# A change to a kernel

A Trainium2 kernel in Tile. Each change is traced through the code before it is run; then its result is given, and at the end why.

## The inputs

From the reference program:

~~~python
D_MODEL = 1024
BATCH = 1
SEQ = 512
DEPTH = 2
HEAD_DIM = 64
ROPE_THETA = 10000.0
EPS = 1e-6
NEG = -1e30
D_FF = 4 * D_MODEL
N_MEM = 256
MEM_HEADS = 4
NSA_HEADS = 12
NSA_KV_HEADS = 3
NSA_GQA = NSA_HEADS // NSA_KV_HEADS
CMP_BLOCK = 32
CMP_STRIDE = 16
CMP_HIDDEN = 256
SEL_BLOCK = 64
SEL_TOPK = 16
WINDOW = 512
NSA_Q_BLOCK = 32
SEL_FORCE = 1e9
DIL_PATTERNS = ((128, 1), (512, 4), (2048, 16))
N_DIL_GROUPS = 3
DIL_SLOTS = 8
DIL_Q_BLOCK = 64
N_A_LAYERS = DEPTH // 2
N_B_LAYERS = DEPTH - N_A_LAYERS
MEM_W = MEM_HEADS * HEAD_DIM
A_Q = NSA_HEADS * HEAD_DIM
A_KV = NSA_KV_HEADS * HEAD_DIM
A_GATES = 3 * NSA_HEADS
A_IN = A_Q + 6 * A_KV + MEM_W + A_GATES
A_OUT = A_Q + MEM_W
A_SPLITS = (A_Q, A_Q + A_KV, A_Q + 2 * A_KV, A_Q + 3 * A_KV, A_Q + 4 * A_KV, A_Q + 5 * A_KV, A_Q + 6 * A_KV, A_Q + 6 * A_KV + MEM_W)
B_Q = N_DIL_GROUPS * DIL_SLOTS * HEAD_DIM
B_IN = B_Q + MEM_W
B_OUT = DIL_SLOTS * HEAD_DIM + MEM_W
SHARED_KV = 2 * DIL_SLOTS * HEAD_DIM
~~~

The reference program's inputs, by name, type and shape:

~~~text
x: float32 [1, 512, 1024]
mem: float32 [1, 256, 1024]
attn_norm: float32 [2, 1024]
mlp_norm: float32 [2, 1024]
w_up: float32 [2, 1024, 4096]
w_down: float32 [2, 4096, 1024]
mem_norm: float32 [2, 1024]
w_mem_kv: float32 [2, 1024, 512]
mem_q_norm: float32 [2, 64]
mem_k_norm: float32 [2, 64]
a_w_in: float32 [1, 1024, 2212]
a_w_out: float32 [1, 1024, 1024]
a_q_norm: float32 [1, 64]
a_k_norm: float32 [1, 3, 64]
a_cmp_pos: float32 [1, 2, 32, 64]
a_cmp_w1: float32 [1, 2, 2048, 256]
a_cmp_b1: float32 [1, 2, 256]
a_cmp_w2: float32 [1, 2, 256, 64]
a_cmp_b2: float32 [1, 2, 64]
kv_norm: float32 [1024]
w_kv_shared: float32 [1024, 1024]
kv_k_norm: float32 [64]
b_w_in: float32 [1, 1024, 1792]
b_w_out: float32 [1, 768, 1024]
b_q_norm: float32 [1, 3, 64]
~~~

## The kernel

This version passes the check below. Parts that the changes do not touch are left out, as marked.

~~~python
from contextlib import ExitStack
import numpy as np
import concourse.bass as bass
import concourse.tile as tile
from concourse import mybir
F32 = mybir.dt.float32
F32R = mybir.dt.float32r
AF = mybir.ActivationFunctionType
ALU = mybir.AluOpType
AX = mybir.AxisListType
P = 128
D = 1024
S = 512
NB = 4
KT = 8
HD = 64
EPS = 1e-6
NMEM = 256
NEGM = -1e30
GV = ["attn0", "mlp0", "kv", "attn1", "mlp1", "mem0", "mem1"]
GR = ["aq", "ak1", "ak2", "ak0", "mq0", "mk0", "mq1", "mk1", "kk", "bq0", "bq1", "bq2", "b2k", "b2v"]
def bcast(ap, dim, n):
    a = [list(x) for x in ap.ap]
    a.insert(dim, [0, n])
    return bass.AP(tensor=ap.tensor, offset=ap.offset, ap=a)
def kpair(ki, hl):
    return ki[:, hl : hl + 2, :].rearrange("p t d -> p (t d)")
class K:
    def __init__(self, ctx, tc, ins, out):
# ... lines 30 to 50 stand in the diff
        nc = self.nc
        p = t.shape[0]
        shp = list(t.shape)
        ln = self.t("sm", shp)
        y0 = self.t("sm", shp)
        a = self.t("sm", shp)
        nc.scalar.activation(ln, t, AF.Ln)
        nc.scalar.activation(y0, ln, AF.Exp, scale=-0.5)
        nc.vector.tensor_tensor(out=a, in0=y0, in1=y0, op=ALU.mult)
        nc.vector.scalar_tensor_tensor(out=a, in0=a, scalar=-0.5, in1=t, op0=ALU.mult, op1=ALU.mult)
        nc.vector.scalar_tensor_tensor(out=out, in0=a, scalar=1.5, in1=y0, op0=ALU.add, op1=ALU.mult)
    def wload(self, src, lo="v"):
        nc = self.nc
        n = src.shape[-1]
        st = self.t("st", [P, n])
        nc.sync.dma_start(st, src)
        w = self.t("w", [P, 2, n], F32R)
        nc.scalar.activation(w[:, 0, :], st, AF.Copy)
        e = nc.vector if lo == "v" else nc.gpsimd
        e.tensor_tensor(out=w[:, 1, :], in0=st, in1=w[:, 0, :], op=ALU.subtract)
        return w
    def mm3(self, ps, lh, rh, start, stop):
        mm = self.nc.tensor.matmul
        mm(ps, lh[0], rh[0], start=start, stop=False)
        mm(ps, lh[0], rh[1], start=False, stop=False)
        mm(ps, lh[1], rh[0], start=False, stop=stop)
    def gcol(self, gname):
        g = self.t("gcur", [P, HD])
        self.nc.gpsimd.dma_start(g[:, 0:KT], self.ins["gv"][GV.index(gname)])
        return g
# ... lines 81 to 83 left out
        self.nc.gpsimd.dma_start(g, bass.AP(tensor=src.tensor, offset=src.offset, ap=[[0, P], [1, n * HD]]))
        return g
    def part(self, dst, src, g):
        nc = self.nc
        nc.scalar.activation(dst[:, 0], src, AF.Copy, scale=g)
        nc.vector.scalar_tensor_tensor(
            out=dst[:, 1], in0=src, scalar=g, in1=dst[:, 0], op0=ALU.mult, op1=ALU.subtract
        )
    def xg(self, x, gname):
        g = self.gcol(gname)
        out = []
        for k in range(KT):
            a = self.t("act", [P, 2, S], F32R)
            self.part(a, x[k], g[:, k : k + 1])
            out.append(a)
        return out
    def split(self, dst, src, hi="a"):
        nc = self.nc
        if hi == "a":
            nc.scalar.activation(dst[:, 0], src, AF.Copy)
# ... lines 104 to 129 stand in the diff
        nc.gpsimd.dma_start(self.cs, ins["cs"])
        self.ccm = self.c("ccm", [P, NB, 32])
        nc.gpsimd.dma_start(self.ccm, ins["ccm"])
        self.zc = self.c("zc", [P, 1])
        nc.gpsimd.dma_start(self.zc, ins["zc"])
        self.idr = self.c("idr", [P, P], F32R)
        nc.vector.tensor_copy(self.idr, self.idf)
        self.onr = self.c("onr", [P, P], F32R)
        o = self.t("tmp", [P, P])
        nc.vector.memset(o, 1.0)
        nc.vector.tensor_copy(self.onr, o)
        self.bm0 = self.c("bm0", [P, 256], F32R)
        self.bm12 = self.c("bm12", [P, 2, P], F32R)
# ... lines 143 to 148 left out
    def stats_bcast(self, want):
        nc = self.nc
        ps = self.ps(self.pO, [P, S])
        for k in range(KT):
            q = self.t("raw", [P, S])
            nc.scalar.activation(q, self.x[k], AF.Square)
            s = self.t("act", [P, 2, S], F32R)
            nc.vector.tensor_copy(s[:, 0, :], q)
            nc.gpsimd.tensor_tensor(out=s[:, 1, :], in0=q, in1=s[:, 0, :], op=ALU.subtract)
            nc.tensor.matmul(ps, self.onr, s[:, 0, :], start=k == 0, stop=False)
            nc.tensor.matmul(ps, self.onr, s[:, 1, :], start=False, stop=k == KT - 1)
        t = self.t("raw", [P, S])
        nc.vector.tensor_scalar(out=t, in0=ps, scalar1=1.0 / D, scalar2=EPS, op0=ALU.mult, op1=ALU.add)
        if want == "R2":
            r2 = self.t("raw", [P, S])
            nc.vector.reciprocal(out=r2, in_=t)
            return r2
        pt = self.ps(self.pT, [P, NB, 32])
        for b in range(NB):
            nc.tensor.transpose(pt[:, b, :], t[0:32, b * P : (b + 1) * P], self.idf[0:32, 0:32])
        return self.rcols(pt[:, :, 0])
# ... lines 170 to 179 left out
    def stats_rows(self, src, n):
# ... lines 181 to 183 left out
        for b in range(n):
            st = self.t("st", [P, D])
# ... lines 186 to 189 left out
    def normf(self, raw, nh, e, post=None):
# ... lines 191 to 201 left out
    def rope(self, G, cs):
        e = self.nc.gpsimd
        p, nh, _ = G.shape
        B = self.t("tmp", [p, nh, HD])
        h4 = lambda a: a.rearrange("p h (t d) -> p h t d", t=2)
        cb = lambda j: bcast(bcast(cs[:, j, :], 1, 2), 1, nh)
# ... lines 208 to 211 left out
    def mem_kv(self, l):
        nc, ins = self.nc, self.ins
        r, e = self.stats_rows(ins["mem"], 2)
        g = self.gcol(f"mem{l}")
        tiles = []
        for j in range(2):
            st = self.t("st", [P, 4, NMEM])
            nc.sync.dma_start(st, ins["memT"][j])
            for jj in range(2):
                a = self.t("act", [P, 2, 2, NMEM], F32R)
                for q in range(2):
                    k = j * 4 + jj * 2 + q
                    self.part(a[:, :, q, :], st[:, jj * 2 + q, :], g[:, k : k + 1])
                tiles.append(a)
        kf = self.t("memf", [P, 2, 2, 256])
        def evac(b, ps):
            nc.scalar.activation(kf[:, b, 1, :], ps[:, 256:512], AF.Copy, scale=r[:, b : b + 1])
            f = self.normf(ps[:, 0:256], 4, e[:, b : b + 1])
            nc.vector.tensor_tensor(
                out=kf[:, b, 0, :].rearrange("p (h d) -> p h d", d=HD),
                in0=ps[:, 0:256].rearrange("p (h d) -> p h d", d=HD), in1=bcast(f, 2, HD), op=ALU.mult,
            )
        stat = lambda k, b: [tiles[k // 2][:, h, k % 2, b * P : (b + 1) * P] for h in (0, 1)]
        self.proj(None, ins["w_mem"][l], 512, evac, blocks=2, stat=stat)
        return kf
    def mem_attn(self, l, kf, xg, wsrc, e):
        nc = self.nc
        q4 = [self.t("q4", [P, 2, S], F32R) for _ in range(2)]
        gq = self.grow(f"mq{l}")
        nc.vector.tensor_scalar(out=gq, in0=gq, scalar1=HD**-0.5, scalar2=None, op0=ALU.mult)
        def evac(b, ps):
            f = self.normf(ps, 4, e[:, b : b + 1])
            G = self.t("tmp", [P, 4, HD])
            nc.vector.tensor_tensor(
                out=G, in0=ps.rearrange("p (h d) -> p h d", d=HD), in1=bcast(gq[:, 0], 1, 4), op=ALU.mult
            )
            blk = slice(b * P, (b + 1) * P)
            self.q_out(G, f, [q4[0][:, :, blk], q4[1][:, :, blk]])
        self.proj(xg, wsrc, 256, evac, per=4)
        gk = self.grow(f"mk{l}", tag="gcur")
        kk = [self.t("k4", [P, 4, NMEM], F32R) for _ in range(2)]
        for b in range(2):
# ... lines 254 to 257 left out
            ki = self.t("qki", [P, 4, 3, HD], F32R)
# ... lines 259 to 265 left out
        for pr in range(2):
            O = self.ps(self.pO, [P, S])
            pTs = []
            for hp in range(2):
                h = pr * 2 + hp
                pT = self.t("pt4", [P, 2, S])
                for ih in range(2):
                    Sp = self.ps(self.pS, [P, 2, NMEM])
# ... lines 274 to 280 left out
                    p, sm = self.soft(Sp, 2, NMEM)
# ... lines 282 to 298 left out
            oT = self.t("act", [P, 2, S], F32R)
            self.split(oT, O)
            outs.append(oT)
        return outs
    def ksplit(self, ki, src):
        nc = self.nc
        nc.vector.tensor_copy(ki[:, :, 0, :], src)
        nc.vector.tensor_copy(ki[:, :, 2, :], src)
        nc.vector.tensor_tensor(out=ki[:, :, 1, :], in0=src, in1=ki[:, :, 0, :], op=ALU.subtract)
    def soft(self, Sp, nb, n):
        nc = self.nc
# ... lines 310 to 316 stand in the diff
    def pscale(self, p, c):
        self.nc.gpsimd.tensor_scalar(out=p, in0=p, scalar1=c, scalar2=1.0, op0=ALU.mult, op1=ALU.mult)
    def evT(self, dst, src):
        self.n += 1
        if self.n % 2:
            self.nc.vector.tensor_copy(dst, src)
        else:
            self.nc.scalar.activation(dst, src, AF.Copy)
    def q_out(self, t, f, dsts):
# ... lines 326 to 332 left out
        for j in range(0, nq, 4):
            n = min(4, nq - j)
            pt = self.ps(self.pT, [P, n, P])
            for h in range(n):
                nc.tensor.transpose(pt[:, h, :].bitcast(F32R), qi[:, j + h].rearrange("p t d -> p (t d)"), self.idr)
            for h in range(0, n, 2):
                d = dsts[(j + h) // 2]
                if callable(d):
                    d(pt[:, h : h + 2, :])
                else:
# ... lines 343 to 356 stand in the diff
        for b in range(NB):
            t = raw0[b]
            nc.vector.tensor_scalar(
                out=gt[:, b, :], in0=t[:, 384:420], scalar1=nr[:, b : b + 1], scalar2=80.0, op0=ALU.mult, op1=ALU.min
            )
            nc.scalar.activation(gt[:, b, :], gt[:, b, :], AF.Exp)
# ... lines 363 to 381 stand in the diff
        nc.gpsimd.dma_start(csc, ins["csc"])
        kc2s = [self.t("w", [P, 3 * S + 16]) for _ in range(2)]
        for kc2 in kc2s:
            nc.vector.memset(kc2[:, 3 * S - 1 :], 0.0)
        for j in range(3):
            pt = self.ps(self.pT, [P, S])
            for b in range(NB):
                nc.tensor.transpose(pt[:, b * P : (b + 1) * P], raw0[b][:, j * P : (j + 1) * P], self.idf)
# ... lines 390 to 395 left out
        for which in range(2):
            kc2 = kc2s[which]
            ps = self.ps(self.pacc, [96, 256])
            ws = [self.wload(ins["w_c1"][which, j]) for j in range(4)]
            for j in range(4):
                tbf = self.t("tmp", [P, 4, 96])
                src = bass.AP(
                    tensor=kc2.tensor, offset=kc2[:, 8 * j :].offset,
                    ap=[list(kc2.ap[0]), [2, 4], [S, 3], [16, 32]],
                )
                pj = pos[:, which, 4 * j : 4 * j + 4]
                nc.vector.tensor_tensor(
# ... lines 408 to 414 stand in the diff
                        ps, [tb[:, h, i, :] for h in (0, 1)],
                        [ws[j][:, h, i * 256 : (i + 1) * 256] for h in (0, 1)],
                        j == 0 and i == 0, j == 3 and i == 3,
                    )
            b1 = self.t("tmp", [96, 256])
            src = ins["b_c1"]
            nc.gpsimd.dma_start(b1, bass.AP(tensor=src.tensor, offset=src.offset + 256 * which, ap=[[0, 96], [1, 256]]))
            u = self.t("raw", [96, 256])
            nc.vector.tensor_tensor(out=u, in0=ps, in1=b1, op=ALU.add)
# ... lines 424 to 442 left out
            if which == 0:
# ... lines 444 to 449 left out
                G = self.t("tmp", [96, 1, HD])
# ... lines 451 to 454 left out
                ki = self.t("ki", [96, 1, 3, HD], F32R)
                self.ksplit(ki, G)
                pt = self.ps(self.pT, [P, 2, 96])
                for hl in (0, 1):
                    nc.tensor.transpose(pt[:, hl, :].bitcast(F32R), kpair(ki[:, 0], hl), self.idr[0:96, 0:96])
                nc.vector.tensor_copy(KC, pt)
            else:
# ... lines 462 to 477 stand in the diff
        v = self.t("x", [P, NB, 2, HD])
        gn = self.grow("aq", 3)
        nc.vector.tensor_scalar(out=gn[:, 0], in0=gn[:, 0], scalar1=HD**-0.5, scalar2=None, op0=ALU.mult)
        def evac(b, ps):
            nc.scalar.activation(v[:, b].rearrange("p a d -> p (a d)"), ps[:, 384:512], AF.Copy, scale=r[:, b : b + 1])
            f = self.normf(ps[:, 0:384], 6, e[:, b : b + 1])
            h6 = ps[:, 0:384].rearrange("p (h d) -> p h d", d=HD)
            t = self.t("tmp", [P, 6, HD])
            nc.vector.tensor_tensor(out=t[:, 0:4], in0=h6[:, 0:4], in1=bcast(gn[:, 0], 1, 4), op=ALU.mult)
            nc.vector.tensor_tensor(out=t[:, 4:6], in0=h6[:, 4:6], in1=gn[:, 1:3], op=ALU.mult)
            self.rope(t, self.cs[:, b])
            blk = slice(b * P, (b + 1) * P)
            self.q_out(t, f, [q4[0][:, :, blk], q4[1][:, :, blk]])
            ki = self.t("ki", [P, 2, 3, HD], F32R)
            self.ksplit(ki, t[:, 4:6])
            pt = self.ps(self.pT, [P, 2, 2, P])
            for hl in (0, 1):
                for br in (0, 1):
# ... lines 496 to 503 stand in the diff
            for h in range(4):
                for hl in (0, 1):
                    nc.tensor.matmul(
                        Sc[:, h, :], q4[h // 2][:, h % 2, i * P : (i + 1) * P], KC[:, hl, g * 32 : (g + 1) * 32],
                        start=hl == 0, stop=hl == 1,
                    )
            s = self.t("tmp", [P, 4, 32])
            nc.vector.tensor_tensor(out=s, in0=Sc, in1=bcast(self.ccm[:, i, :], 1, 4), op=ALU.add)
# ... lines 512 to 518 left out
            gc = gt[:, i, :].rearrange("p (h b) -> p h b", b=3)[:, 4 * g : 4 * g + 4, 0]
            if i == 0:
                nc.vector.scalar_tensor_tensor(out=z, in0=z, scalar=self.zc, in1=gc, op0=ALU.mult, op1=ALU.mult)
            else:
                nc.vector.tensor_tensor(out=z, in0=z, in1=gc, op=ALU.mult)
            nc.gpsimd.tensor_tensor(out=s, in0=s, in1=bcast(z, 2, 32), op=ALU.mult)
            nc.tensor.transpose(pc[:, i * P : (i + 1) * P], s.rearrange("p h c -> p (h c)"), self.idf)
        nc.vector.tensor_copy(pcT, pc)
# ... lines 527 to 533 stand in the diff
                nj = 2 * half + 2
                for br in range(2):
                    for j in range(nj):
                        o = P if j == nj - 1 else 0
# ... lines 538 to 546 stand in the diff
        return outs
    def half_a(self, g, h, q, kk, half, gt):
        nc = self.nc
        if half == 0:
            t = self.t("pt4", [P, 2, 2, 256])
            out = [t[:, 0], t[:, 1]]
        else:
            out = [self.t("pt4", [P, 4, 256]) for _ in range(2)]
        for ii in range(2):
            i = half * 2 + ii
            n = (i + 1) * P
            blk = slice(i * P, (i + 1) * P)
            sm = self.t("sm2", [P, 2])
            if i <= 1:
                Sp = self.ps(self.pS, [P, 2, n])
# ... lines 562 to 564 left out
                Sb = [Sp[:, 0, :], Sp[:, 1, :]]
                nm = self.t("sm", [P, 2])
                nc.vector.tensor_reduce(out=nm, in_=Sp, axis=AX.X, op=ALU.max, negate=True)
                nms = [nm[:, 0:1], nm[:, 1:2]]
            else:
                Sb, nms = [], []
                for br in range(2):
                    Sp = self.ps(self.pS, [P, n])
                    for hl in (0, 1):
                        nc.tensor.matmul(Sp, q[:, blk], kk[hl][:, br, 0:n], start=hl == 0, stop=False)
                    nc.tensor.matmul(Sp[:, blk], self.idr, self.cm, start=False, stop=True)
                    nm = self.t("sm", [P, 1])
# ... lines 577 to 667 stand in the diff
                rw = ps[:, hf * 256 : (hf + 1) * 256]
                f = self.normf(rw, 4, e[:, b : b + 1])
                kh = kt[:, hf * 4 : hf * 4 + 4]
                nc.vector.tensor_tensor(
                    out=kh, in0=rw.rearrange("p (h d) -> p h d", d=HD), in1=bcast(gk[:, 0], 1, 4), op=ALU.mult
# ... lines 673 to 687 stand in the diff
        nc.vector.tensor_scalar(out=gq, in0=gq, scalar1=HD**-0.5, scalar2=None, op0=ALU.mult)
        def evac(b, ps):
            f = self.normf(ps, 6, e[:, b : b + 1])
            t = self.t("tmp", [P, 6, HD])
            nc.vector.tensor_tensor(
                out=t.rearrange("p (g s) d -> p g s d", s=2), in0=ps.rearrange("p (g s d) -> p g s d", s=2, d=HD),
                in1=bcast(gq, 2, 2), op=ALU.mult,
# ... lines 695 to 707 stand in the diff
            ki = self.t("ki", [P, 2, 3, HD], F32R)
            self.ksplit(ki, kn[b][:, 2 * sp : 2 * sp + 2, :])
            pt = self.ps(self.pT, [P, 2, 2, P])
            for s in range(2):
                for hl in (0, 1):
# ... lines 713 to 728 stand in the diff
        O1 = self.ps(self.pO, [P, S])
# ... lines 730 to 787 stand in the diff
            for s in range(2):
                nc.tensor.matmul(
                    O0[s * 64 : s * 64 + 64, j * P : j * P + n], vn[:, j, s * HD : (s + 1) * HD], pT0[s][:, j, 0:n],
                    start=j == 0, stop=j == NB - 1,
                )
        for r in range(4):
            for s in range(2):
                nc.tensor.matmul(
                    O1[s * 64 : s * 64 + 64, r * P : (r + 1) * P], vp[:, r, s * HD : (s + 1) * HD], pT1[s][:, r, :],
                    start=True, stop=True,
                )
        pt = self.ps(self.pT, [4, S])
# ... lines 800 to 806 stand in the diff
        s0 = self.t("stt", [P, NB, 4])
        nc.vector.tensor_copy(s0, pt)
        m = self.t("sm", [P, NB, 2])
        nc.vector.tensor_tensor(out=m, in0=s0[:, :, 0:2], in1=st1[:, :, 0:2], op=ALU.min)
        ee = self.t("sm", [P, 2, NB, 2])
        nc.vector.tensor_tensor(out=ee[:, 0], in0=m, in1=s0[:, :, 0:2], op=ALU.subtract)
        nc.vector.tensor_tensor(out=ee[:, 1], in0=m, in1=st1[:, :, 0:2], op=ALU.subtract)
        nc.scalar.activation(ee, ee, AF.Exp)
# ... lines 815 to 824 left out
        pt = self.ps(self.pT, [8, S])
# ... lines 826 to 829 left out
        rows = self.t("raw", [8, S], F32R)
        nc.vector.tensor_copy(rows, pt)
        acc = self.t("raw", [P, S])
        for w_, O in enumerate((O0, O1)):
            pc = self.ps(self.pT, [P, S])
            nc.tensor.matmul(pc, self.sel[:, w_, :], rows, start=True, stop=True)
            cb = self.t("raw", [P, S])
# ... lines 837 to 855 stand in the diff
        k = K(ctx, tc, ins, out)
        nc = tc.nc
        xd = k.dram.tile([KT, P, S], F32, name="xd")
        k.setup()
        k.layer_a()
        if stop != "a":
            k.mlp(0, xd)
# ... lines 863 to 869 left out
def constants():
    c = {}
    c["ident"] = np.eye(P, dtype=np.float32)
    q, kk = np.arange(P)[:, None], np.arange(P)[None, :]
    neg = lambda ok: np.where(ok, 0.0, NEGM).astype(np.float32)
    caus = neg(kk <= q)
    t = np.arange(S).reshape(NB, P).T[:, :, None]
    blk = np.arange(32)[None, None, :]
# ... lines 878 to 888 stand in the diff
            for s in range(2):
                sel[part * 4 + w * 2 + s, w, s * 64 : s * 64 + 64] = 1.0
    c["sel"] = sel
    inv = (10000.0 ** (-np.arange(32) / 32.0)).astype(np.float32)
    def cs(pos):
        ang = (pos.astype(np.float32)[:, None] * inv[None, :]).astype(np.float32).astype(np.float64)
        return np.stack([np.cos(ang), np.sin(ang)], axis=1).astype(np.float32)
    c["cs"] = np.ascontiguousarray(cs(np.arange(S)).reshape(NB, P, 2, 32).transpose(1, 0, 2, 3))
    c["csc"] = np.tile(cs(np.arange(32) * 16 + 31), (3, 1, 1))
    return c
def layout(inp):
# ... lines 900 to 908 left out
    gv = [a["attn_norm"][0], a["mlp_norm"][0], a["kv_norm"], a["attn_norm"][1], a["mlp_norm"][1],
# ... lines 910 to 922 left out
    q, kc, vc, ks, vs, kw, vw, qm, gl = np.split(wa, np.cumsum([768, 192, 192, 192, 192, 192, 192, 256])[:], axis=1)
    o["w_a0"] = ktiles(np.concatenate([kc, vc, gl], axis=1), 2)
# ... lines 925 to 929 left out
    o["w_am"] = ktiles(qm, 4)
    o["w_ao"] = mtiles(a["a_w_out"][0])
# ... lines 932 to 937 left out
    o["w_kv"] = np.stack([ktiles(wk[:, :512], 2), ktiles(wk[:, 512:], 2)])
    wb = a["b_w_in"][0]
    wq = wb[:, :1536].reshape(D, 3, 4, 2, HD)
    o["w_bq"] = np.stack([ktiles(ca(wq[:, :, s]).reshape(D, 384), 2) for s in range(4)])
    o["w_bm"] = ktiles(ca(wb[:, 1536:]), 4)
    o["w_bo"] = mtiles(a["b_w_out"][0])
# ... lines 944 to 953 left out
    ins = {
        k: nc.dram_tensor(f"in_{k}_dram", v.shape, mybir.dt.from_np(v.dtype), kind="ExternalInput").ap()
        for k, v in arrays.items()
    }
# ... lines 958 to 963 left out
~~~

## The check

Each version is built for the chip and then run in the instruction-level simulator with its race detector on. The run must end, and the outputs must be finite and agree with the reference within bounds. A version can fail by a data race, a semaphore race, a deadlock, NaN or inf, wrong values, a read of memory that it has not written, or a refusal by the build. The simulator fills memory that was never written with NaN and refuses most reads of bytes that still belong to an earlier tile. Tile gives a tile its slot at its first write; tiles of one tag take their slots in the order in which the code first writes them, while other ready work may be reordered; a deadlock over slots is found when the kernel is built.

## Change 1, to the kernel above

~~~diff
--- before.py
+++ after.py
@@ -30,21 +30,22 @@
         self.tc, self.nc, self.ins, self.out = tc, tc.nc, ins, out
         ps = lambda n, b: ctx.enter_context(tc.tile_pool(name=n, bufs=b, space=bass.MemoryType.PSUM))
         sb = lambda n, b: ctx.enter_context(tc.tile_pool(name=n, bufs=b))
-        self.pacc, self.pS, self.pT, self.pO = ps("acc", 2), ps("ps", 2), ps("pt", 2), ps("po", 2)
+        self.pacc, self.pS, self.pT, self.pO = ps("acc", 1), ps("ps", 3), ps("pt", 2), ps("po", 2)
         self.one = sb("one", 1)
         self.sb = sb("sb", 1)
         self.dram = ctx.enter_context(tc.tile_pool(name="dram", bufs=1, space=bass.MemoryType.DRAM))
         self.n = 0
+        self.lab = "s"
     BUFS = dict(
-        act=12, st=2, w=5, k4=4, q4=3, pt4=3, p4=2, raw=3, tmp=4, qki=2, ki=2, x=8, sm=10, sm2=6, memf=1,
-        gcur=1, gain=2, stt=4,
+        act=12, st=3, w=5, k4=4, q4=3, pt4=3, p2=6, raw=3, tmp=4, qki=2, ki=2, x=8, sm=10, sm2=6, memf=1,
+        gcur=1, gain=2, stt=4, vcb=1,
     )
     def t(self, tag, shape, dt=F32):
         self.n += 1
-        return self.sb.tile(shape, dt, name=f"{tag}_{self.n}", tag=tag, bufs=self.BUFS[tag])
+        return self.sb.tile(shape, dt, name=f"{self.lab}_{tag}_{self.n}", tag=tag, bufs=self.BUFS[tag])
     def ps(self, pool, shape, dt=F32):
         self.n += 1
-        return pool.tile(shape, dt, name=f"ps{self.n}", tag=pool.name)
+        return pool.tile(shape, dt, name=f"{self.lab}_{pool.name}_{self.n}", tag=pool.name)
     def c(self, name, shape, dt=F32):
         return self.one.tile(shape, dt, name=name)
     def rsqrt(self, t, out, n):
@@ -104,26 +105,44 @@
         else:
             nc.vector.tensor_copy(dst[:, 0], src)
         nc.vector.tensor_tensor(out=dst[:, 1], in0=src, in1=dst[:, 0], op=ALU.subtract)
-    def proj(self, xg, wsrc, n, evac, blocks=NB, per=2, stat=None):
-        ws = [self.wload(wsrc[j]) for j in range(KT // per)]
+    def proj(self, xg, wsrc, n, evac, blocks=NB, per=2, stat=None, wide=False, pool=None, lo="v"):
+        ws = []
+        if not stat:
+            stat = lambda k, b: [xg[k][:, h, b * P : (b + 1) * P] for h in (0, 1)]
+        def step(ps, k, b):
+            w = ws[k // per]
+            o = (k % per) * n
+            self.mm3(ps, stat(k, b), [w[:, h, o : o + n] for h in (0, 1)], k == 0, k == KT - 1)
+        if wide:
+            banks = [self.ps(self.pacc if b == 0 else self.pS, [P, n]) for b in range(blocks)]
+            for k in range(KT):
+                if k % per == 0:
+                    ws.append(self.wload(wsrc[k // per]))
+                for b in range(blocks):
+                    step(banks[b], k, b)
+            for b in range(blocks):
+                evac(b, banks[b])
+            return
+        for j in range(KT // per):
+            ws.append(self.wload(wsrc[j], lo[j % len(lo)]))
         for b in range(blocks):
-            ps = self.ps(self.pacc, [P, n])
+            ps = self.ps(pool or self.pacc, [P, n])
             for k in range(KT):
-                w = ws[k // per]
-                o = (k % per) * n
-                if stat:
-                    lh = stat(k, b)
-                else:
-                    lh = [xg[k][:, h, b * P : (b + 1) * P] for h in (0, 1)]
-                self.mm3(ps, lh, [w[:, h, o : o + n] for h in (0, 1)], k == 0, k == KT - 1)
+                step(ps, k, b)
             evac(b, ps)
     def setup(self):
         nc, ins = self.nc, self.ins
+        nc.scalar.preload_act_table_set("natural_log_exp_and_others")
         self.x = []
+        g = self.gcol("attn0")
+        self.xg0 = []
         for k in range(KT):
             x = self.t("x", [P, S])
-            nc.sync.dma_start(x, ins["xT"][k])
-            self.x.append(x)
+            nc.scalar.dma_start(x, ins["xT"][k])
+            a = self.t("act", [P, 2, S], F32R)
+            self.part(a, x, g[:, k : k + 1])
+            self.xg0.append(a)
+        self.x = [None] * KT
         self.idf = self.c("idf", [P, P])
         nc.gpsimd.dma_start(self.idf, ins["ident"])
         self.cs = self.c("cs", [P, NB, 2, 32])
@@ -310,7 +329,7 @@
         nm = self.t("sm", [P, nb])
         sm = self.t("sm2", [P, nb])
         nc.vector.tensor_reduce(out=nm, in_=Sp, axis=AX.X, op=ALU.max, negate=True)
-        p = self.t("p4", [P, nb, n])
+        p = self.t("p2", [P, nb, n])
         for b in range(nb):
             nc.scalar.activation(p[:, b, :], Sp[:, b, :], AF.Exp, bias=nm[:, b : b + 1], accum_out=sm[:, b : b + 1])
         return p, sm
@@ -343,14 +362,14 @@
                     nc.scalar.activation(d, pt[:, h : h + 2, :], AF.Copy)
     def layer_a(self):
         nc, ins = self.nc, self.ins
-        xg = self.xg(self.x, "attn0")
+        xg = self.xg0
         gt = self.c("gt", [P, NB, 36])
         raw0 = []
         def evac0(b, ps):
             t = self.t("x", [P, 420])
             nc.scalar.activation(t, ps, AF.Copy)
             raw0.append(t)
-        self.proj(xg, ins["w_a0"], 420, evac0)
+        self.proj(xg, ins["w_a0"], 420, evac0, wide=True)
         r, e = self.stats_rows(ins["xn"], NB)
         nr = self.c("nr", [P, NB])
         nc.vector.tensor_scalar(out=nr, in0=r, scalar1=-1.0, scalar2=None, op0=ALU.mult)
@@ -363,19 +382,22 @@
             nc.vector.tensor_scalar(out=gt[:, b, :], in0=gt[:, b, :], scalar1=1.0, scalar2=None, op0=ALU.add)
             nc.vector.reciprocal(out=gt[:, b, :], in_=gt[:, b, :])
             nc.scalar.activation(t[:, 0:384], t[:, 0:384], AF.Copy, scale=r[:, b : b + 1])
-        KC, VCB = self.compress(raw0)
+        ga = self.proj_a(0, xg, r, e, self.pS)
         kf = self.mem_kv(0)
-        om = self.mem_attn(0, kf, xg, ins["w_am"], e)
+        KC, vc = self.compress(raw0)
         oT = []
         for g in range(3):
-            oT += self.group_a(g, xg, r, e, KC, VCB, gt)
+            oT += self.attn_a(g, *ga, KC, vc, gt)
+            if g < 2:
+                ga = self.proj_a(g + 1, xg, r, e, lo="gv")
+        oT += self.mem_attn(0, kf, xg, ins["w_am"], e)
+        self.outpart(oT[:4], ins["w_ao"], ins["xT"], 0)
         self.kf1 = self.mem_kv(1)
-        self.outproj(oT + om, ins["w_ao"], ins["xT"])
+        self.outpart(oT[4:], ins["w_ao"], None, 4)
     def compress(self, raw0):
         nc, ins = self.nc, self.ins
         KC = self.c("KC", [P, 2, 96], F32R)
-        VCB = self.c("VCB", [P, 3, 2, P])
-        nc.vector.memset(VCB, 0.0)
+        vc = self.c("vc", [96, HD])
         pos = self.c("cpos", [P, 2, 16])
         nc.gpsimd.dma_start(pos, ins["cpos"])
         csc = self.c("csc", [96, 2, 32])
@@ -408,7 +430,7 @@
                     out=tbf.rearrange("p i (g c) -> p i g c", c=32), in0=src,
                     in1=bcast(bcast(pj, 2, 32), 2, 3), op=ALU.add,
                 )
-                tb = self.t("p4", [P, 2, 4, 96], F32R)
+                tb = self.t("pt4", [P, 2, 4, 96], F32R)
                 self.split(tb, tbf, "v")
                 for i in range(4):
                     self.mm3(
@@ -462,16 +484,9 @@
                 ps = self.ps(self.pacc, [96, HD])
                 for kt in range(2):
                     self.mm3(ps, [gT[:, h, kt, :] for h in (0, 1)], [w2[:, h, kt, :] for h in (0, 1)], kt == 0, kt == 1)
-                vc = self.t("sm2", [96, HD])
                 nc.vector.tensor_tensor(out=vc, in0=ps, in1=b2, op=ALU.add)
-                for g in range(3):
-                    for q in range(4):
-                        nc.scalar.activation(
-                            VCB[32 * q : 32 * q + 32, g, q // 2, (q % 2) * HD : (q % 2 + 1) * HD],
-                            vc[32 * g : 32 * g + 32, :], AF.Copy,
-                        )
-        return KC, VCB
-    def group_a(self, g, xg, r, e, KC, VCB, gt):
+        return KC, vc
+    def proj_a(self, g, xg, r, e, pool=None, lo="v"):
         nc, ins = self.nc, self.ins
         q4 = [self.t("q4", [P, 2, S], F32R) for _ in range(2)]
         kk = [self.t("k4", [P, 2, S], F32R) for _ in range(2)]
@@ -496,8 +511,17 @@
                     nc.tensor.transpose(pt[:, hl, br, :].bitcast(F32R), kpair(ki[:, br], hl), self.idr)
             for hl in (0, 1):
                 nc.vector.tensor_copy(kk[hl][:, :, blk], pt[:, hl])
-        self.proj(xg, ins["w_ag"][g], 512, evac)
-        pc = self.ps(self.pO, [P, S])
+        self.proj(xg, ins["w_ag"][g], 512, evac, pool=pool, lo=lo)
+        return q4, kk, v
+    def attn_a(self, g, q4, kk, v, KC, vc, gt):
+        nc = self.nc
+        VCB = self.t("vcb", [P, 2, P])
+        nc.gpsimd.memset(VCB, 0.0)
+        for q in range(4):
+            nc.scalar.activation(
+                VCB[32 * q : 32 * q + 32, q // 2, (q % 2) * HD : (q % 2 + 1) * HD], vc[32 * g : 32 * g + 32, :], AF.Copy
+            )
+        pc = self.ps(self.pT, [P, S])
         pcT = self.t("x", [P, S])
         for i in range(NB):
             Sc = self.ps(self.pS, [P, 4, 32])
@@ -527,7 +551,6 @@
         outs = []
         for pr in range(2):
             O = self.ps(self.pO, [P, S])
-            nc.tensor.matmul(O, VCB[:, g, pr, :], pcT, start=True, stop=False)
             for half in range(2):
                 pTs = [self.half_a(g, pr * 2 + hp, q4[pr][:, hp, :], kk, half, gt) for hp in range(2)]
                 q0 = half * 256
@@ -538,9 +561,9 @@
                         for hp in range(2):
                             nc.tensor.matmul(
                                 O[hp * 64 : hp * 64 + 64, q0 + o : q0 + 256], v[:, j, br, :],
-                                pTs[hp][br][:, j, o:256], start=False,
-                                stop=br == 1 and j == nj - 1 and half == 1,
+                                pTs[hp][br][:, j, o:256], start=half == 0 and br == 0 and j == 0, stop=False,
                             )
+            nc.tensor.matmul(O, VCB[:, pr, :], pcT, start=False, stop=True)
             oT = self.t("act", [P, 2, S], F32R)
             self.split(oT, O)
             outs.append(oT)
@@ -577,91 +600,101 @@
                     nc.vector.tensor_reduce(out=nm, in_=Sp, axis=AX.X, op=ALU.max, negate=True)
                     Sb.append(Sp)
                     nms.append(nm)
-            p = self.t("p4", [P, 2, n])
+            if i <= 1:
+                pp = self.t("p2", [P, 2, n])
+                p = [pp[:, 0, :], pp[:, 1, :]]
+            else:
+                p = [self.t("p2", [P, n]) for _ in range(2)]
             for br in range(2):
-                nc.scalar.activation(p[:, br, :], Sb[br], AF.Exp, bias=nms[br], accum_out=sm[:, br : br + 1])
+                nc.scalar.activation(p[br], Sb[br], AF.Exp, bias=nms[br], accum_out=sm[:, br : br + 1])
             c = self.t("sm", [P, 2])
             nc.vector.reciprocal(out=c, in_=sm)
             o = (4 * g + h) * 3 + 1
             nc.vector.tensor_tensor(out=c, in0=c, in1=gt[:, i, o : o + 2], op=ALU.mult)
             for br in range(2):
-                self.pscale(p[:, br, :], c[:, br : br + 1])
+                self.pscale(p[br], c[:, br : br + 1])
             if i <= 1:
                 pt = self.ps(self.pT, [P, 2, i + 1, P])
                 for br in range(2):
                     for j in range(i + 1):
-                        nc.tensor.transpose(pt[:, br, j, :], p[:, br, j * P : (j + 1) * P], self.idf)
+                        nc.tensor.transpose(pt[:, br, j, :], p[br][:, j * P : (j + 1) * P], self.idf)
                 self.evT(t[:, :, 0 : i + 1, ii * P : (ii + 1) * P], pt)
             else:
                 for br in range(2):
                     pt = self.ps(self.pT, [P, i + 1, P])
                     for j in range(i + 1):
-                        nc.tensor.transpose(pt[:, j, :], p[:, br, j * P : (j + 1) * P], self.idf)
+                        nc.tensor.transpose(pt[:, j, :], p[br][:, j * P : (j + 1) * P], self.idf)
                     self.evT(out[br][:, 0 : i + 1, ii * P : (ii + 1) * P], pt)
         return out
-    def outproj(self, oT, wsrc, xsrc):
+    def outpart(self, oT, wsrc, xsrc, k0):
         nc = self.nc
         nk = len(oT)
         for m in range(KT):
-            w = self.wload(wsrc[m])
-            ps = self.ps(self.pacc, [P, S])
+            w = self.wload(wsrc[m][:, k0 * P : (k0 + nk) * P])
+            ps = self.ps(self.pacc if xsrc is not None else self.pS, [P, S])
             for k in range(nk):
                 self.mm3(
                     ps, [w[:, h, k * P : (k + 1) * P] for h in (0, 1)], [oT[k][:, h, :] for h in (0, 1)],
                     k == 0, k == nk - 1,
                 )
-            xo = self.t("st", [P, S])
-            nc.sync.dma_start(xo, xsrc[m])
-            self.x[m] = self.t("x", [P, S])
+            if xsrc is not None:
+                xo = self.t("st", [P, S])
+                nc.sync.dma_start(xo, xsrc[m])
+                self.x[m] = self.t("x", [P, S])
+            else:
+                xo = self.x[m]
             nc.vector.tensor_tensor(out=self.x[m], in0=ps, in1=xo, op=ALU.add)
     A_TAGS = ["k4", "k4", "k4", "k4", "q4", "q4", "pt4", "pt4"]
     def mlp(self, l, dst):
         nc, ins = self.nc, self.ins
         xg = self.xg(self.x, f"mlp{l}")
-        r2 = self.stats_bcast("R2")
+        r2 = None
         for q in range(4):
             a = []
             for j in range(8):
                 w = self.wload(ins["w_up"][l, q * 8 + j], "vg"[j % 2])
-                ps = self.ps(self.pacc, [P, S])
+                ps = self.ps(self.pS, [P, S])
                 for k in range(KT):
                     self.mm3(
                         ps, [w[:, h, k * P : (k + 1) * P] for h in (0, 1)], [xg[k][:, h, :] for h in (0, 1)],
                         k == 0, k == KT - 1,
                     )
-                u = self.t("p4", [P, 2, S])
-                nc.scalar.activation(u[:, 0, :], ps, AF.Relu)
-                nc.vector.scalar_tensor_tensor(
-                    out=u[:, 1, :], in0=ps, scalar=0.0, in1=u[:, 0, :], op0=ALU.max, op1=ALU.mult
-                )
+                u = self.t("p2", [P, S])
+                nc.scalar.activation(u, ps, AF.Relu)
+                nc.vector.scalar_tensor_tensor(out=u, in0=ps, scalar=0.0, in1=u, op0=ALU.max, op1=ALU.mult)
                 t = self.t(self.A_TAGS[j], [P, 2, S], F32R)
-                self.split(t, u[:, 1, :], "v")
+                self.split(t, u, "v")
                 a.append(t)
+                if r2 is None:
+                    r2 = self.stats_bcast("R2")
             for m in range(KT):
                 w = self.wload(ins["w_dn"][l, q * 8 + m], "vg"[m % 2])
-                ps = self.ps(self.pacc, [P, S])
+                ps = self.ps(self.pS, [P, S])
                 for j in range(8):
                     self.mm3(
                         ps, [w[:, h, j * P : (j + 1) * P] for h in (0, 1)], [a[j][:, h, :] for h in (0, 1)],
                         j == 0, j == 7,
                     )
-                y = self.t("tmp", [P, S])
+                y = self.t("p2", [P, S])
                 nc.vector.tensor_tensor(out=y, in0=ps, in1=r2, op=ALU.mult)
                 nc.vector.tensor_tensor(out=self.x[m], in0=self.x[m], in1=y, op=ALU.add)
                 if q == 3:
                     nc.sync.dma_start(dst[m], self.x[m])
     def layer_b(self, xd):
         nc, ins = self.nc, self.ins
-        r, e = self.stats_bcast("col")
         xk = self.xg(self.x, "kv")
+        st = []
         vd = self.dram.tile([S, 512], F32, name="vd")
         def evac_v(b, ps):
             t = self.t("raw", [P, 512])
-            nc.scalar.activation(t, ps, AF.Copy, scale=r[:, b : b + 1])
+            nc.scalar.activation(t, ps, AF.Copy, scale=st[0][:, b : b + 1])
             nc.gpsimd.dma_start(vd[b * P : (b + 1) * P, :], t)
         kn = []
         gk = self.grow("kk")
         def evac_k(b, ps):
+            if not st:
+                st.extend(self.stats_bcast("col"))
+            e = st[1]
             kt = self.t("x", [P, 8, HD])
             kn.append(kt)
             for hf in range(2):
@@ -673,15 +706,22 @@
                 )
                 self.rope(kh, self.cs[:, b])
                 nc.vector.tensor_tensor(out=kh, in0=kh, in1=bcast(f, 2, HD), op=ALU.mult)
-        self.proj(xk, ins["w_kv"][0], 512, evac_k)
-        self.proj(xk, ins["w_kv"][1], 512, evac_v)
+        self.proj(xk, ins["w_kv"][0], 512, evac_k, pool=self.pS)
+        self.proj(xk, ins["w_kv"][1], 512, evac_v, pool=self.pS)
         xg = self.xg(self.x, "attn1")
-        om = self.mem_attn(1, self.kf1, xg, ins["w_bm"], e)
-        oT = [self.pair_b(sp, xg, e, kn, vd) for sp in range(4)]
-        self.outproj(oT + om, ins["w_bo"], xd)
+        e = st[1]
+        oT = []
+        pb = self.proj_b(0, xg, e)
+        for sp in range(4):
+            oT.append(self.attn_b(sp, pb, kn, vd))
+            if sp < 3:
+                pb = self.proj_b(sp + 1, xg, e)
+        oT += self.mem_attn(1, self.kf1, xg, ins["w_bm"], e)
+        self.outpart(oT[:3], ins["w_bo"], xd, 0)
+        self.outpart(oT[3:], ins["w_bo"], None, 3)
     def perm(self, ap):
-        return ap.rearrange("p (a b r) -> p r b a", r=4, b=4)
-    def pair_b(self, sp, xg, e, kn, vd):
+        return ap.rearrange("p (u r) -> p r u", r=4)
+    def proj_b(self, sp, xg, e):
         nc, ins = self.nc, self.ins
         q4 = [self.t("q4", [P, 2, S], F32R) for _ in range(3)]
         gq = self.grow("bq0", 3)
@@ -695,13 +735,13 @@
             )
             self.rope(t, self.cs[:, b])
             def permuted(q):
-                def put(pt):
-                    for s in range(2):
-                        d = q[:, s, :].rearrange("p (r b a) -> p r b a", b=4, a=32)[:, :, :, 8 * b : 8 * b + 8]
-                        nc.vector.tensor_copy(d, self.perm(pt[:, s, :]))
-                return put
+                d = q.rearrange("p s (r u) -> p s r u", r=4)[:, :, :, 32 * b : 32 * b + 32]
+                return lambda pt: nc.vector.tensor_copy(d, pt.rearrange("p s (u r) -> p s r u", r=4))
             self.q_out(t, f, [q4[0][:, :, b * P : (b + 1) * P], permuted(q4[1]), permuted(q4[2])])
-        self.proj(xg, ins["w_bq"][sp], 384, evac)
+        self.proj(xg, ins["w_bq"][sp], 384, evac, pool=self.pS if sp == 0 else None, lo="gv")
+        return q4
+    def attn_b(self, sp, q4, kn, vd):
+        nc = self.nc
         kn4 = [self.t("k4", [P, 2, S], F32R) for _ in range(2)]
         kp4 = [self.t("k4", [P, 2, S], F32R) for _ in range(2)]
         for b in range(NB):
@@ -713,16 +753,13 @@
                     nc.tensor.transpose(pt[:, s, hl, :].bitcast(F32R), kpair(ki[:, s], hl), self.idr)
             for s in range(2):
                 nc.scalar.activation(kn4[s][:, :, b * P : (b + 1) * P], pt[:, s], AF.Copy)
-                for hl in (0, 1):
-                    d = kp4[s][:, hl, :].rearrange("p (r b a) -> p r b a", b=4, a=32)[:, :, :, 8 * b : 8 * b + 8]
-                    nc.vector.tensor_copy(d, self.perm(pt[:, s, hl, :]))
+                d = kp4[s].rearrange("p t (r u) -> p t r u", r=4)[:, :, :, 32 * b : 32 * b + 32]
+                nc.vector.tensor_copy(d, pt[:, s].rearrange("p t (u r) -> p t r u", r=4))
         vn = self.t("x", [P, NB, P])
         cols = slice(sp * P, (sp + 1) * P)
         nc.sync.dma_start(vn, vd[:, cols].rearrange("(b p) c -> p b c", p=P))
         vp = self.t("x", [P, NB, P])
-        vr = vd[:, cols].rearrange("(a b r) c -> b a r c", r=4, b=4)
-        for b in range(4):
-            nc.sync.dma_start(vp[b * 32 : (b + 1) * 32], vr[b])
+        nc.sync.dma_start(vp, vd[:, cols].rearrange("(u r) c -> u r c", r=4))
         st0 = self.t("stt", [P, NB, 4])
         st1 = self.t("stt", [P, NB, 4])
         O0 = self.ps(self.pO, [P, S])
@@ -730,58 +767,70 @@
         pT0, pT1 = [], []
         for s in range(2):
             t0 = self.t("pt4", [P, NB, 256])
-            for i in range(NB):
-                j0 = max(i - 1, 0)
-                n = (i - j0 + 1) * P
-                Sp = self.ps(self.pS, [P, n])
-                for hl in (0, 1):
-                    nc.tensor.matmul(
-                        Sp, q4[0][:, s, i * P : (i + 1) * P], kn4[s][:, hl, j0 * P : j0 * P + n],
-                        start=hl == 0, stop=False,
+            t0f = t0.rearrange("p j q -> p (j q)")
+            for ih in range(2):
+                sizes = [P, 256] if ih == 0 else [256, 256]
+                Sp = self.ps(self.pS, [P, sum(sizes)])
+                o = 0
+                for ii in range(2):
+                    i, n = 2 * ih + ii, sizes[ii]
+                    for hl in (0, 1):
+                        nc.tensor.matmul(
+                            Sp[:, o : o + n], q4[0][:, s, i * P : (i + 1) * P],
+                            kn4[s][:, hl, (i + 1) * P - n : (i + 1) * P], start=ii == 0 and hl == 0, stop=False,
+                        )
+                    nc.tensor.matmul(Sp[:, o : o + n], self.idr, self.bm0[:, 256 - n :], start=False, stop=ii == 1)
+                    o += n
+                nm = st0[:, 2 * ih : 2 * ih + 2, s]
+                if ih:
+                    nc.vector.tensor_reduce(
+                        out=nm, in_=Sp.rearrange("p (i k) -> p i k", i=2), axis=AX.X, op=ALU.max, negate=True
                     )
-                nc.tensor.matmul(Sp, self.idr, self.bm0[:, 256 - n :], start=False, stop=True)
-                p = self.t("p4", [P, n])
-                nc.vector.tensor_reduce(out=st0[:, i, s : s + 1], in_=Sp, axis=AX.X, op=ALU.max, negate=True)
-                nc.scalar.activation(
-                    p, Sp, AF.Exp, bias=st0[:, i, s : s + 1], accum_out=st0[:, i, 2 + s : 3 + s]
-                )
-                pt = self.ps(self.pT, [P, n // P, P])
-                for jj in range(n // P):
-                    nc.tensor.transpose(pt[:, jj, :], p[:, jj * P : (jj + 1) * P], self.idf)
-                if i == 0:
-                    self.evT(t0[:, 0, 0:P], pt[:, 0, :])
                 else:
-                    d = bass.AP(
-                        tensor=t0.tensor, offset=t0[:, i - 1, P:].offset,
-                        ap=[list(t0.ap[0]), [P, 2], [1, P]],
+                    nc.vector.tensor_reduce(out=nm[:, 0:1], in_=Sp[:, 0:P], axis=AX.X, op=ALU.max, negate=True)
+                    nc.vector.tensor_reduce(out=nm[:, 1:2], in_=Sp[:, P:], axis=AX.X, op=ALU.max, negate=True)
+                p = self.t("p2", [P, sum(sizes)])
+                o = 0
+                for ii in range(2):
+                    i, n = 2 * ih + ii, sizes[ii]
+                    nc.scalar.activation(
+                        p[:, o : o + n], Sp[:, o : o + n], AF.Exp, bias=nm[:, ii : ii + 1],
+                        accum_out=st0[:, i, 2 + s : 3 + s],
                     )
-                    self.evT(d, pt)
+                    o += n
+                pt = self.ps(self.pT, [P, o])
+                for jj in range(o // P):
+                    nc.tensor.transpose(pt[:, jj * P : (jj + 1) * P], p[:, jj * P : (jj + 1) * P], self.idf)
+                self.evT(t0f[:, ih * 384 : ih * 384 + o], pt)
             pT0.append(t0)
             t1 = self.t("pt4", [P, NB, P])
-            for r in range(4):
-                blk = slice(r * P, (r + 1) * P)
-                Sp = self.ps(self.pS, [P, 2, P])
-                for g in range(2):
-                    for hl in (0, 1):
-                        nc.tensor.matmul(
-                            Sp[:, g, :], q4[1 + g][:, s, blk], kp4[s][:, hl, blk],
-                            start=g == 0 and hl == 0, stop=False
-                        )
-                nc.tensor.matmul(Sp, self.idr, self.bm12, start=False, stop=True)
-                p = self.t("p4", [P, 2, P])
+            pt = self.ps(self.pT, [P, NB, P])
+            for rh in range(2):
+                Sp = self.ps(self.pS, [P, 2, 2, P])
+                for rr in range(2):
+                    blk = slice((2 * rh + rr) * P, (2 * rh + rr + 1) * P)
+                    for g in range(2):
+                        for hl in (0, 1):
+                            nc.tensor.matmul(
+                                Sp[:, rr, g, :], q4[1 + g][:, s, blk], kp4[s][:, hl, blk],
+                                start=rr == 0 and g == 0 and hl == 0, stop=False,
+                            )
+                nc.tensor.matmul(Sp, self.idr, bcast(self.bm12, 1, 2), start=False, stop=True)
+                nm = st1[:, 2 * rh : 2 * rh + 2, s]
                 nc.vector.tensor_reduce(
-                    out=st1[:, r, s : s + 1], in_=Sp.rearrange("p g k -> p (g k)"), axis=AX.X, op=ALU.max, negate=True
+                    out=nm, in_=Sp.rearrange("p r g k -> p r (g k)"), axis=AX.X, op=ALU.max, negate=True
                 )
-                nc.scalar.activation(
-                    p.rearrange("p g k -> p (g k)"), Sp.rearrange("p g k -> p (g k)"), AF.Exp,
-                    bias=st1[:, r, s : s + 1], accum_out=st1[:, r, 2 + s : 3 + s],
-                )
-                nc.gpsimd.tensor_tensor(out=p[:, 0, :], in0=p[:, 0, :], in1=p[:, 1, :], op=ALU.add)
-                if r % 2 == 0:
-                    pt = self.ps(self.pT, [P, 2, P])
-                nc.tensor.transpose(pt[:, r % 2, :], p[:, 0, :], self.idf)
-                if r % 2:
-                    self.evT(t1[:, r - 1 : r + 1, :], pt)
+                p = self.t("p2", [P, 2, 2, P])
+                for rr in range(2):
+                    r = 2 * rh + rr
+                    nc.scalar.activation(
+                        p[:, rr].rearrange("p g k -> p (g k)"), Sp[:, rr].rearrange("p g k -> p (g k)"), AF.Exp,
+                        bias=nm[:, rr : rr + 1], accum_out=st1[:, r, 2 + s : 3 + s],
+                    )
+                nc.gpsimd.tensor_tensor(out=p[:, :, 0, :], in0=p[:, :, 0, :], in1=p[:, :, 1, :], op=ALU.add)
+                for rr in range(2):
+                    nc.tensor.transpose(pt[:, 2 * rh + rr, :], p[:, rr, 0, :], self.idf)
+            self.evT(t1, pt)
             pT1.append(t1)
         for j in (0, 2, 1, 3):
             n = min(2, NB - j) * P
@@ -800,7 +849,7 @@
         for b in range(NB):
             nc.tensor.transpose(pt[:, b * P : (b + 1) * P], st0[:, b, :], self.idf)
         row = self.t("raw", [4, S])
-        nc.vector.tensor_copy(row.rearrange("p (r b a) -> p r b a", b=4, a=32), self.perm(pt))
+        nc.vector.tensor_copy(row.rearrange("p (r u) -> p r u", r=4), self.perm(pt))
         pt = self.ps(self.pT, [P, NB, 4])
         for r_ in range(NB):
             nc.tensor.transpose(pt[:, r_, :], row[:, r_ * P : (r_ + 1) * P], self.idf[0:4, 0:4])
@@ -837,19 +886,17 @@
             nc.scalar.activation(cb, pc, AF.Copy)
             if w_ == 0:
                 nc.vector.tensor_tensor(
-                    out=acc.rearrange("p (r b a) -> p r b a", b=4, a=32), in0=self.perm(O),
-                    in1=cb.rearrange("p (r b a) -> p r b a", b=4, a=32), op=ALU.mult,
+                    out=acc.rearrange("p (r u) -> p r u", r=4), in0=self.perm(O),
+                    in1=cb.rearrange("p (r u) -> p r u", r=4), op=ALU.mult,
                 )
             else:
                 nc.vector.tensor_tensor(out=cb, in0=O, in1=cb, op=ALU.mult)
                 nc.vector.tensor_tensor(out=acc, in0=acc, in1=cb, op=ALU.add)
         oT = self.t("act", [P, 2, S], F32R)
-        ap = acc.rearrange("p (r b a) -> p a b r", b=4, a=32)
-        nc.vector.tensor_copy(oT[:, 0, :].rearrange("p (a b r) -> p a b r", b=4, r=4), ap)
-        nc.vector.tensor_tensor(
-            out=oT[:, 1, :].rearrange("p (a b r) -> p a b r", b=4, r=4), in0=ap,
-            in1=oT[:, 0, :].rearrange("p (a b r) -> p a b r", b=4, r=4), op=ALU.subtract,
-        )
+        ap = acc.rearrange("p (r u) -> p u r", r=4)
+        nat = lambda a: a.rearrange("p (u r) -> p u r", r=4)
+        nc.vector.tensor_copy(nat(oT[:, 0, :]), ap)
+        nc.vector.tensor_tensor(out=nat(oT[:, 1, :]), in0=ap, in1=nat(oT[:, 0, :]), op=ALU.subtract)
         return oT
 def build(tc, ins, out, stop=None):
     with ExitStack() as ctx:
@@ -878,11 +925,8 @@
     c["ccm"] = neg((16 * blk + 31 <= t) & (blk < 31))
     c["zc"] = (np.arange(P)[:, None] >= 31).astype(np.float32)
     c["bm0"] = np.concatenate([neg(kk >= q), caus], axis=1)
-    b_, a_ = np.arange(P) // 32, np.arange(P) % 32
-    tt = 4 * b_ + 16 * a_
-    ok1 = tt[None, :] <= tt[:, None]
-    ok2 = ok1 & (b_[None, :] == b_[:, None])
-    c["bm12"] = np.stack([neg(ok1), neg(ok2)], axis=1)
+    ok2 = (kk <= q) & (kk % 4 == q % 4)
+    c["bm12"] = np.stack([caus, neg(ok2)], axis=1)
     sel = np.zeros((8, 2, P), np.float32)
     for w in range(2):
         for part in range(2):
~~~

### Trace

**Step 1. Hunks.**
- `__init__`/BUFS: PSUM pools become acc 1, ps 3, pt 2, po 2; `st` 3; `p4` (2) gives way to `p2` (6); new tag `vcb` (1); names gain a label.
- `proj`: `wide`, `pool` and `lo` arguments. `setup`: a table preload, x loaded on the ACT queue, and `xg0` built there.
- `soft`: tag `p2`. `layer_a`: new order, with `mem_attn` after the groups and `outpart` twice.
- `compress`: returns `vc` [96,64]; `tb` moves to `pt4`. `group_a` splits into `proj_a` and `attn_a`; `pc` moves to pT; the VCB matmul goes last.
- `half_a`: `p` per branch. `mlp`: statistics delayed, `u` and `y` in `p2`.
- `layer_b`: statistics inside `evac_k`; `proj_b`/`attn_b`; permutation (r u) instead of (r b a); batched scores. `constants`: new `bm12`.

**Step 2. PSUM banks and `wide`.** 1+3+2+2 = 8 banks, as many as exist. `wide` takes one pacc bank and three pS banks, each [128,420] fp32 = 1680 bytes, inside 2 KiB. At k=0 each bank gets `start`, at k=7 `stop`; weights 0..3 are appended at k=0,2,4,6 and `ws[k // per]` always exists. Four `w` tiles fit in five slots. Evacuation to four `x` tiles needs the setup x tiles gone, and their only reader is `part`. This closes.

**Step 3. Space.** Largest tiles in bytes: act 49152, st 12288, w 40960, k4 16384, q4 12288, pt4 12288, p2 12288, raw 6144, x 16384, tmp 6144 (1536 each, since `y` left it), qki 6144 assumed, ki 3072, memf 4096, gcur 256, gain 1536, vcb 1024, stt 256. That is 200704. Small tags add about 2800 and constants about 8700, giving near 212200. The Trainium skill's SBUF page leaves about 208 KiB, 212992 bytes, after the descriptor scratch. It fits by under 1 KiB. `qki` and some staging tiles sit in left-out lines, so this is likely rather than proved.

**Step 4. Names.** `p4` no longer has an entry in BUFS. Every printed use has become `p2` or `pt4`; left-out lines cannot be checked. `self.x = [None] * KT` comes before any `outpart`; first readers of `self.x` are `mlp` and its `stats_bcast`, after both `outpart` calls wrote all eight. `preload_act_table_set` is a call whose definition is not visible.

**Step 5. The accumulator O in `attn_a`.** Does losing the full-width start break the sums? At half 0, br 0, j 0: nj=2, so o=0, and each hp starts on 64 partitions × columns 0:256. The PSUM page says this clears the whole bank's bits over the written quadrants only, so hp 0 clears quadrants 0–1 and hp 1 quadrants 2–3. Half 1, j 0 (nj=4, o=0) finds clear bits in 256:512 and overwrites. Later matmuls add, and the VCB matmul adds over all 512 columns with `stop`. Could half 1 be issued before the start? Both are TensorE writes into one tile, and same-bank TensorE pairs keep queue order. Sound.

**Step 6. VCB.** Zeroed by gpsimd in SBUF, then four ACT copies from `vc[32g:32g+32]` to partitions 32q. For g=2 the rows are 64..95 of 96. The `vcb` slot for g=1 waits for the last matmul of g=0, which needs nothing later.

**Step 7. Slots of `act` in layer_a.** xg0 holds 8 of 12. `mem_kv(0)` takes 4 and returns them. Groups 0 and 1 leave four oT, giving 12. Group 2's oT tiles are 13 and 14, while xg is still needed by `mem_attn`, later in the code. Deadlock? The release of xg needs the `w_am` projection, which needs pacc, pT, two q4, sm, tmp and qki. sm must be first written in code order, so all of group 2's `half_a` comes first. Those calls need pS, pT, p2 and pt4, not act. pr 0 holds one pO bank, pr 1 the second; `pc` now lives in pT, so pO is enough. After pr 1, group 2's q4 tiles are free, so `mem_attn` projects and frees xg, and tiles 13 to 16 proceed. mem's own O comes after that. No cycle closes.

**Step 8. `pt4` with three slots.** Half 1 writes four tiles: hp0/br0, hp0/br1, hp1/br0, hp1/br1. The fourth waits for the first, read by br 0 matmuls that need only tiles one and three. In `attn_b`, t0,t1,t0,t1 is also four; the last waits for t0 of s=0, released by the O0 matmuls, which need only the two t0. The held `pt` blocks one pT bank, and O0 needs none.

**Step 9. `layer_b` slots.** self.x fills all 8 x slots, and kt needs one. act has 8 xk; the statistics' eight `s` tiles pass through the other 4, then xg[0..3] for attn1 take those and free x[0..3], exactly enough for four kt. The projections finish, xk goes, the rest follows. `st` is extended at b=0 of `evac_k`, before `evac_v` reads `st[0]`. Afterwards 8 xg + 4 oT = 12, and mem's two wait for its own projection only. q4 needs all three for each pair, and `proj_b(sp+1)` follows `attn_b(sp)`.

**Step 10. Permutation.** Token t sits at r=t%4, u=t//4; block b fills u = 32b..32b+31. Shapes [P,2,4,32] match on both sides for q and k. `vp[u, r]` reads row 4u+r. Equal t%16 within r means equal u%4, which is `kk % 4 == q % 4`; `caus` covers the other group. `row`, `acc` and `nat` use the same map.

**Step 11. Batched scores.** ih=0: p holds (q0,k0),(q1,k0),(q1,k1) at t0f columns 0,128,256. ih=1 begins at 384: (q2,k1),(q2,k2),(q3,k2),(q3,k3) up to 896. The reader takes `[:, j, 0:n]`, so j=1 covers 256..511 = (q1,k1),(q2,k1). Correct. Only one `start` per bank; the other regions find clear bits and overwrite. In the second part the mask `bcast(self.bm12, 1, 2)` is 2×2×128 = 512 columns, one bank.

**Step 12. Output and mlp.** `outpart` slices 512 columns at 0 and 512 (layer a) and 384 each (layer b), matching the oT order. The second call adds in place to `x[m]`. In `mlp`, `r2` is built after the first up group and before any x update; `u` in place reads and writes the same element.

**Step 13. Weighing.** No fault was found. The riskiest new access is group 2's oT waiting for xg while `mem_attn` stands later; it closes with `self.proj(xg, wsrc, 256, evac, per=4)`, which needs no act slot. What remains is thin space and unseen lines. The forecast is a pass.

Verdict before the run: it passes the check (chance of passing: 79 in 100).

### Result

The version passed the check.

## Why change 1 passed

A near version deadlocked:

~~~text
DeadlockException: Deadlock detected!
Tile s_gcur_978_3715 (needed by I-3716, InstDMACopy from kernel.py::85) is waiting for a slot of tag 'gcur' of pool 'sb' (bufs=1); all of that tag's slots are held by s_gcur_451_1871.
Tile s_vcb_740_2901 (needed by I-2902, InstMemset from kernel.py::520) is waiting for a slot of tag 'vcb' of pool 'sb' (bufs=1); all of that tag's slots are held by s_vcb_483_2002.
[cut]
~~~

From that version to this one:

~~~diff
--- before.py
+++ after.py
@@ -384,4 +384,5 @@
             nc.scalar.activation(t[:, 0:384], t[:, 0:384], AF.Copy, scale=r[:, b : b + 1])
         ga = self.proj_a(0, xg, r, e, self.pS)
+        kf = self.mem_kv(0)
         KC, vc = self.compress(raw0)
         oT = []
@@ -390,6 +391,4 @@
             if g < 2:
                 ga = self.proj_a(g + 1, xg, r, e, lo="gv")
-            if g == 0:
-                kf = self.mem_kv(0)
         oT += self.mem_attn(0, kf, xg, ins["w_am"], e)
         self.outpart(oT[:4], ins["w_ao"], ins["xT"], 0)
~~~

The weakest place is the position of `kf = self.mem_kv(0)` in `layer_a`. `act=12`; `self.xg0` holds eight slots until the projection in `mem_attn`. `mem_kv` fills four more `act` tiles and frees them only after its own projection. Here it stands before the first `attn_a`: 8+4=12, and it finishes.

The near version called it under `if g == 0`, after `attn_a(0)` had made two `oT` tiles: 8+2+4=14. The third `act` tile of `mem_kv` then finds no slot, so `part` cannot finish reading `g`. That fits `s_gcur_451_1871` being held while `s_gcur_978_3715`, the `tag="gcur"` tile in `mem_attn`, waits.

By tile counts `s_vcb_483_2002` is group 1's and `s_vcb_740_2901` group 2's. Likely group 1 stalls because its `sm` tiles come after those of the blocked `evac` in `mem_kv`; the printed part of the message does not name `act` or `sm`.

The rule comes from the check's text and the code: a tag's tiles are first written in code order, so the `act` tiles of `mem_kv` cannot be passed by later ones. That deadlock was found at build time, so no program reached a chip.

The trace in hindsight. The forecast was right, with one false clause in step 4. Step 4 names `mlp` and its `stats_bcast` as the first readers of `self.x`, after both `outpart` calls; the second `outpart` call reads it first, in `xo = self.x[m]`. This is harmless, because the first call has written all eight tiles by then, and step 12 has it right. Step 7 decided it: "xg0 holds 8 of 12. `mem_kv(0)` takes 4 and returns them", 8+4=12, recounted. It gave that clause no weight and named group 2's `oT` tiles as the riskiest place; the near version shows the call's position to be the fragile point. Step 3's 200704 recounts exactly; its 212200 rests on estimates and left-out shapes, and the pass settles that space suffices. The pass also settles step 4's doubts over `p4` in unseen lines and `preload_act_table_set`. Step 7's claim for `mem_attn` rests partly on left-out lines.

To carry over. When a call that fills several tiles of a shared tag is moved among loops that keep tiles of that tag, add the live tiles at its new position and compare with the tag's `bufs`. The tag named in a deadlock message may be only a victim of the tag that ran out.
